# A change to a kernel

A Trainium2 kernel in raw Bass. Each change is traced through the code before it is run; then its result is given, and at the end why.

## The inputs

From the reference program:

~~~python
D_MODEL = 1024
BATCH = 1
SEQ = 256
DEPTH = 2
DEC_BATCH = 8
DEC_SEQ = 8
PAST_LEN = 2048
PAGE_SIZE = 128
MIX_WIDTH = D_MODEL
A_WIDTH = MIX_WIDTH // 2
B_WIDTH = MIX_WIDTH - A_WIDTH
CHUNK_A = 128
A_HEADS = 4
A_HEAD_DIM = A_WIDTH // A_HEADS
B_EXPAND = 128
B_HEADS = B_WIDTH // B_EXPAND
B_DK = B_EXPAND
B_DV = B_WIDTH // B_HEADS
B_QK = B_HEADS * B_DK
CHUNK_B = 64
IN_COLS = 2 * A_WIDTH + 2 * B_QK + 2 * B_WIDTH
SPLITS = [A_WIDTH, 2 * A_WIDTH, 2 * A_WIDTH + B_QK, 2 * A_WIDTH + 2 * B_QK, 2 * A_WIDTH + 2 * B_QK + B_WIDTH]
D_FF = 2816
N_EXPERTS = 8
TOP_K = 2
N_DENSE = (DEPTH + 1) // 2
N_MOE = DEPTH // 2
ALPHA = (2.0 * DEPTH) ** 0.25
BETA = (8.0 * DEPTH) ** -0.25
LN_EPS = 1e-5
RMS_EPS = 1e-6
kernel_name = "hymba_gmlp_hgrn2_deepnorm_adaln_moe_step"
_drawn_inputs = setup_inputs
def setup_inputs(seed: int = 0) -> dict:
    key = jax.random.key(seed)
    ks = jax.random.split(key, 32)
    def nrm(k, shape, scale):
        return jax.random.normal(k, shape, jnp.float32) * scale
    d = D_MODEL
    gate_offset = jnp.concatenate([jnp.zeros((2 * d,), jnp.float32), jnp.ones((d,), jnp.float32),
                                   jnp.zeros((2 * d,), jnp.float32), jnp.ones((d,), jnp.float32)])
    return {
        'x_prompt': nrm(ks[0], (BATCH, SEQ, d), 1.0),
        'x_sample': nrm(ks[1], (DEC_BATCH, DEC_SEQ, d), 1.0),
        'state_hgrn': nrm(ks[2], (DEPTH, DEC_BATCH, B_HEADS, B_DK, B_DV), 0.5),
        'c_prompt': nrm(ks[3], (BATCH, d), 1.0),
        'c_sample': nrm(ks[4], (DEC_BATCH, d), 1.0),
        'w_ada': nrm(ks[5], (DEPTH, d, 6 * d), 0.2 * d ** -0.5),
        'b_ada': nrm(ks[6], (DEPTH, 6 * d), 0.02) + gate_offset,
        'w_in': nrm(ks[7], (DEPTH, d, IN_COLS), d ** -0.5),
        'w_out': nrm(ks[8], (DEPTH, MIX_WIDTH, d), BETA * MIX_WIDTH ** -0.5),
        'a_ln_w': 1.0 + nrm(ks[9], (DEPTH, A_WIDTH), 0.02),
        'a_ln_b': nrm(ks[10], (DEPTH, A_WIDTH), 0.02),
        'a_ws': nrm(ks[11], (DEPTH, A_HEADS, CHUNK_A, CHUNK_A), CHUNK_A ** -0.5),
        'a_bs': 1.0 + nrm(ks[12], (DEPTH, A_HEADS, CHUNK_A), 0.02),
        'lb_logits': nrm(ks[13], (DEPTH, B_QK), 0.5),
        'b_norm_w': 1.0 + nrm(ks[14], (DEPTH, B_DV), 0.02),
        'ln1_w': 1.0 + nrm(ks[15], (DEPTH, d), 0.02),
        'ln1_b': nrm(ks[16], (DEPTH, d), 0.02),
        'ln2_w': 1.0 + nrm(ks[17], (DEPTH, d), 0.02),
        'ln2_b': nrm(ks[18], (DEPTH, d), 0.02),
        'w_ff_gate': nrm(ks[19], (N_DENSE, d, D_FF), d ** -0.5),
        'w_ff_up': nrm(ks[20], (N_DENSE, d, D_FF), d ** -0.5),
        'w_ff_down': nrm(ks[21], (N_DENSE, D_FF, d), BETA * D_FF ** -0.5),
        'w_router': nrm(ks[22], (N_MOE, d, N_EXPERTS), d ** -0.5),
        'e_gate': nrm(ks[23], (N_MOE, N_EXPERTS, d, D_FF), d ** -0.5),
        'e_up': nrm(ks[24], (N_MOE, N_EXPERTS, d, D_FF), d ** -0.5),
        'e_down': nrm(ks[25], (N_MOE, N_EXPERTS, D_FF, d), BETA * D_FF ** -0.5),
    }
def setup_inputs(seed=0):
    import zlib
    import numpy as np
    out = dict(_drawn_inputs(seed))
    spreads = {}
    factors = {'a_ln_w': 8.018, 'a_ln_b': 8.204, 'a_bs': 4.836, 'b_norm_w': 6.038}
    for name, (base, spread) in spreads.items():
        noise = np.random.default_rng([zlib.crc32(name.encode()), seed]).standard_normal(out[name].shape)
        drawn = base * np.exp(spread * noise) if base else spread * noise
        out[name] = __import__('jax').numpy.asarray(drawn.astype(out[name].dtype))
    for name, factor in factors.items():
        out[name] = (out[name] * factor).astype(out[name].dtype)
    return out
~~~

## The kernel

This version passes the check below. Parts that the changes do not touch are left out, as marked.

~~~python
from contextlib import ExitStack
import concourse.bass as bass
from concourse import mybir
ALU = mybir.AluOpType
ACT = mybir.ActivationFunctionType
AX = mybir.AxisListType
F32 = mybir.dt.float32
F32R = mybir.dt.float32r
I32 = mybir.dt.int32
P = 128
class Signal:
    def __init__(self, sem, per=1, base=0):
        self.sem, self.per, self.base = sem, per, base
    def at(self, turn, i=0):
        return turn * self.per + (self.base + i + 1)
def hybrid_trunk(nc, x_prompt, x_sample, state_hgrn, c_prompt, c_sample, w_ada, b_ada, w_in, w_out,
# ... lines 17 to 19 left out
    D = x_prompt.shape[2]
# ... lines 21 to 23 left out
    T = TP + TS
    DEPTH = w_ada.shape[0]
    KD = D // P
    H = a_ws.shape[1]
    AW = H * P
    NE = w_router.shape[2]
    DFF = w_ff_gate.shape[2]
# ... lines 31 to 35 left out
    NT = len(TILES)
    CW = 256
    SLOT = KD * CW
    NFC = DFF // CW
# ... lines 40 to 42 left out
    WIN_ORDER = [6, 7, 4, 5, 8, 9, 2, 3, 0, 1, 10, 11]
# ... lines 44 to 47 left out
    RAW, SPL = 4, 3
# ... lines 49 to 52 left out
    MOE_ORDER = [("gate", 0), ("up", 0)]
# ... lines 54 to 56 left out
    NMC = len(MOE_ORDER)
# ... lines 58 to 66 left out
    for n, key in enumerate(stream):
# ... lines 68 to 72 left out
    NSPLIT = len(split_index)
    SKIP = -NMC % (RAW * SPL)
    assert (NMC + SKIP) % RAW == 0 and NMC % SPL == 0
    MOE_RAW0 = len(stream)
    with ExitStack() as ctx:
        def sb(name, shape, dt=F32, c=ctx):
            return c.enter_context(nc.sbuf_tensor(name, shape, dt))
        def signal(name, per=1, base=0):
            return Signal(ctx.enter_context(nc.semaphore(name)), per, base)
        raw = sb("raw_ring", [P, RAW, SLOT])
        w_hi = sb("w_hi", [P, SPL, SLOT], F32R)
        w_lo = sb("w_lo", [P, SPL, SLOT], F32R)
# ... lines 85 to 87 left out
        ident = sb("ident", [P, P])
        ones = sb("ones", [P, P])
        before = sb("before", [P, P])
# ... lines 91 to 116 left out
            S = sb("S", [P, H, T], c=c1)
# ... lines 118 to 131 left out
        with ExitStack() as c2:
            hf = sb("hf", [P, KD, T], c=c2)
            accT = sb("accT", [P, KD, T], c=c2)
            tok_hi = sb("tok_hi", [P, NT, D], F32R, c=c2)
            tok_lo = sb("tok_lo", [P, NT, D], F32R, c=c2)
            G = sb("G", [P, NT, NE, P], F32R, c=c2)
            GT = sb("GT", [P, NE, T], F32R, c=c2)
            y_hi = sb("y_hi", [P, D], F32R, c=c2)
            y_lo = sb("y_lo", [P, D], F32R, c=c2)
            sil = sb("sil", [P, 2 * T], c=c2)
            aa = sb("aa", [P, 2 * T], c=c2)
# ... lines 143 to 145 left out
            wslot = sb("wslot", [P, NE], c=c2)
            cnt = sb("cnt", [P, 16], c=c2)
            rounds_i = sb("rounds_i", [P, 1], I32, c=c2)
            yf = hf[:, 0:4, :].rearrange("p k t -> p (k t)")[:, 0:D]
            xg_hi, xg_lo = (a[:].rearrange("p k t -> p (k t)")[:, 0:KD * P].rearrange("p (k t) -> p k t", k=KD)
                            for a in (act_hi, act_lo))
            aT_hi, aT_lo = (a[:].rearrange("p k t -> p (k t)")[:, KD * P:KD * P + 2 * P]
# ... lines 153 to 159 left out
        bank = [ctx.enter_context(nc.psum_tensor(f"bank{i}", [P, 512], F32)) for i in range(8)]
# ... lines 161 to 168 left out
        raw_in = [signal(f"raw_in{i}") for i in range(RAW)]
        hi_ready = signal("hi_ready")
        lo_ready = signal("lo_ready")
# ... lines 172 to 245 left out
        GT_mm = signal("GT_mm", NE)
        GT_read = signal("GT_read", NE)
        wsl_mm = signal("wsl_mm")
        wsl_ready = signal("wsl_ready")
        gx_mm = signal("gx_mm", 2)
        xg_hi_ready = signal("xg_hi_ready", 2)
        xg_lo_ready = signal("xg_lo_ready", 2)
        eg_mm = signal("eg_mm", NFC)
        eg_read = signal("eg_read", NFC)
        eu_mm = signal("eu_mm", NFC)
        ea_ready = signal("ea_ready", NFC)
        eT_mm = signal("eT_mm", NFC)
        ea_hi = signal("ea_hi", NFC)
        ea_lo = signal("ea_lo", NFC)
        ed_mm = signal("ed_mm", NFC)
# ... lines 261 to 264 left out
        sc_read = signal("sc_read", KD, base=1)
# ... lines 266 to 283 left out
        def slot_as(buf, s, kind):
            if kind == "down":
                return buf[:, s, :].rearrange("p (j n) -> p j n", n=D)
            return buf[:, s, :].rearrange("p (k n) -> p k n", n=CW)
        def moe_raw(j):
            step = SKIP + j
            s = (MOE_RAW0 + step) % RAW
            use = sum(1 for i in range(j) if (MOE_RAW0 + SKIP + i) % RAW == s)
            per = sum(1 for i in range(NMC) if (MOE_RAW0 + SKIP + i) % RAW == s)
            return s, use, per
        RAW_USES = [sum(1 for n in range(MOE_RAW0) if n % RAW == s) for s in range(RAW)]
        @block.sync
        def _(sp):
# ... lines 297 to 306 left out
            for n, key in enumerate(stream):
                if n >= RAW:
# ... lines 309 to 311 left out
                    else:
                        sp.wait_ge(lo_ready.sem, split_index[old] + 1)
                sp.dma_start(slot_as(raw, n % RAW, key[0]), chunk_source(*key)).then_inc(raw_in[n % RAW].sem, 16)
            sp.wait_ge(rounds_ready.sem, 1)
            rounds = sp.value_load(rounds_i[0:1, 0:1], min_val=1, max_val=NT)
            with sp.Fori(0, rounds) as rd:
                with sp.Fori(0, NE) as e:
                    it = sp.snap(rd * NE + e)
                    for j, (kind, c) in enumerate(MOE_ORDER):
# ... lines 321 to 325 left out
                        sp.wait_ge(lo_ready.sem, it * NMC + (NSPLIT + old + 1))
# ... lines 327 to 329 left out
                        sp.dma_start(slot_as(raw, s, kind), w).then_inc(raw_in[s].sem, 16)
# ... lines 331 to 402 left out
        def loaded(eng, n):
            eng.wait_ge(raw_in[n % RAW].sem, 16 * (n // RAW + 1))
        def chunk_end(key):
            kind, l, c = key
            if kind == "win":
                w = WIN_ORDER.index(c)
                tiles = sum(NT if WIN_ORDER[v] // 2 in (1, 4) else 2 for v in range(w + 1))
                return proj.sem, proj.at(l, tiles - 1)
            if kind == "wout":
                return wo_mm.sem, wo_mm.at(l, 2 * c + 1)
            if kind == "gate":
                return g_mm.sem, g_mm.at(c, 1)
            if kind == "up":
                return u_mm.sem, u_mm.at(c, 1)
            return d_mm.sem, d_mm.at(c, KD - 1)
        def moe_end(j, it):
            kind, c = MOE_ORDER[j]
            s_ = {"gate": eg_mm, "up": eu_mm, "down": ed_mm}[kind]
            return s_.sem, s_.at(it, c)
# ... lines 422 to 427 stand in the diff
        def _(pe):
            def split_mm(out, xh, xl, wh, wl, start, stop, w_moves=False):
                if w_moves:
                    pe.matmul(out, xh, wh, start=start, stop=False)
                    pe.matmul(out, xh, wl, start=False, stop=False)
                    return pe.matmul(out, xl, wh, start=False, stop=stop)
                pe.matmul(out, wh, xh, start=start, stop=False)
                pe.matmul(out, wh, xl, start=False, stop=False)
                return pe.matmul(out, wl, xh, start=False, stop=stop)
            def ada(l, c):
                n = stream.index(("ada", l, c))
                loaded(pe, n)
# ... lines 440 to 445 left out
                w = slot_as(raw, n % RAW, "ada")
# ... lines 447 to 452 left out
            def split_chunk(key):
                i = split_index[key]
                pe.wait_ge(lo_ready.sem, i + 1)
                return [slot_as(b, i % SPL, key[0]) for b in (w_hi, w_lo)]
            n_proj = [0]
            def win(l, w):
                wh, wl = split_chunk(("win", l, WIN_ORDER[w]))
# ... lines 460 to 462 left out
                for m in range(NT if tok else 2):
# ... lines 464 to 466 left out
                    for kk in range(KD):
# ... lines 468 to 471 left out
                        else:
                            cols = slice(m * P, (m + 1) * P)
# ... lines 474 to 518 left out
            for l in range(DEPTH):
# ... lines 520 to 605 left out
                for c in range(NWO):
                    wh, wl = split_chunk(("wout", l, c))
                    for m in range(2):
# ... lines 609 to 611 left out
                        cols = slice(m * P, (m + 1) * P)
# ... lines 613 to 619 left out
                if l == 0:
                    for kind, c in FFN_ORDER:
                        wh, wl = split_chunk((kind, 0, c))
# ... lines 623 to 636 left out
                        done, read, b0 = (g_mm, g_read, 1) if kind == "gate" else (u_mm, a_ready, 3)
                        for m in range(2):
                            if c:
                                pe.wait_ge(read.sem, read.at(c - 1, m))
# ... lines 641 to 644 left out
                            last.then_inc(done.sem, 1)
                    layer_norm(l, 1)
            pe.wait_ge(h_ready.sem, h_ready.at(DEPTH - 1, 3))
            for t, t0, n in VTILES:
                for kk in range(KD):
                    last = pe.matmul(bank[5][0:n, t * NE:(t + 1) * NE], hf[:, kk, t0:t0 + n], w_rt[:, kk, :],
# ... lines 651 to 653 left out
            for t, t0, n in VTILES:
                for half in range(2):
                    if i >= 4:
                        pe.wait_ge(h2_lo.sem, i - 3)
                    for kk in range(4):
                        last = pe.transpose(bank[1 + i % 4][0:n, kk * P:(kk + 1) * P], hf[:, 4 * half + kk, t0:t0 + n],
                                            ident[:])
# ... lines 661 to 663 left out
            for t, t0, n in VTILES:
                for u in range(t):
                    pe.matmul(bank[6][0:n, t * NE:(t + 1) * NE], ones[:, 0:n], sel[:, u, :], start=(u == 0), stop=False)
                pe.matmul(bank[6][0:n, t * NE:(t + 1) * NE], before[0:n, 0:n], sel[0:n, t, :], start=(t == 0), stop=True)
            for t, t0, n in VTILES:
                last = pe.matmul(bank[6][:, NT * NE:(NT + 1) * NE], ones[0:n, :], sel[0:n, t, :],
# ... lines 670 to 672 left out
            pe.wait_ge(rounds_ready.sem, 1)
            rounds = pe.value_load(rounds_i[0:1, 0:1], min_val=1, max_val=NT)
            with pe.Fori(0, rounds) as rd:
                pe.wait_ge(G_ready.sem, G_ready.at(rd))
                for e in range(NE):
                    if e >= 2:
                        pe.wait_ge(GT_read.sem, GT_read.at(rd, e - 2))
                    for t, t0, n in VTILES:
                        last = pe.transpose(bank[3 + e % 2][:, t0:t0 + n], G[0:n, t, e, :].bitcast(F32), ident[0:n, 0:n])
                    last.then_inc(GT_mm.sem, 1)
                for e in range(NE):
                    for t, t0, n in VTILES:
# ... lines 685 to 748 stand in the diff
            for t, t0, n in VTILES:
                for half in range(2):
                    if i >= 4:
                        pe.wait_ge(out_read.sem, i - 3)
                    for kk in range(4):
                        last = pe.transpose(bank[1 + i % 4][0:n, kk * P:(kk + 1) * P], xT[:, 4 * half + kk, t0:t0 + n],
                                            ident[:])
                    last.then_inc(out_T.sem, 1)
                    i += 1
        @block.scalar
        def _(act):
            links = [0]
# ... lines 761 to 764 left out
            done = [0]
            def make_hi(upto):
                while done[0] <= min(upto, NSPLIT - 1):
                    i = done[0]
                    loaded(act, stream.index(split_keys[i]))
                    if i >= SPL:
                        act.wait_ge(*chunk_end(split_keys[i - SPL]))
                    act.activation(w_hi[:, i % SPL, :], raw[:, place[split_keys[i]], :], ACT.Copy).then_inc(hi_ready.sem, 1)
                    done[0] += 1
            def halves(src, ready, ready_at, sig, sig_l, dst):
                for a in range(2):
                    act.wait_ge(ready.sem, ready_at(a))
                    act.activation(dst[:, 4 * a:4 * a + 4, :], src[:, 4 * a:4 * a + 4, :], ACT.Copy).then_inc(sig.sem, 1)
            def layer_norm(l, i):
                act.wait_ge(mean_mm.sem, mean_mm.at(l, i))
                act.activation(nmean[:], bank[7][:, 0:T], ACT.Copy, scale=-1.0 / D).then_inc(mean_ready.sem, 1)
# ... lines 781 to 789 left out
            act.activation(crow[:], crow[:], ACT.Silu).then_inc(crow_silu.sem, 1)
# ... lines 791 to 793 left out
            for l in range(DEPTH):
                halves(hmix, h_ready, lambda a: h_ready.at(l, a), h_hi, l, act_hi)
                base = split_index[("win", l, WIN_ORDER[0])]
                for w in range(NWIN):
# ... lines 798 to 813 left out
                    if w == 1:
                        act.wait_ge(ws_T.sem, ws_T.at(l, 0))
                        act.activation(wsT[:].rearrange("p h t -> p (h t)"), bank[7][:, :], ACT.Copy).then_inc(ws_read.sem, 1)
# ... lines 817 to 832 left out
                for t, t0, n in VTILES:
                    act.wait_ge(kd_T.sem, kd_T.at(l, t))
                    act.activation(kd[0:n, t, :], bank[3 + t][0:n, :], ACT.Copy).then_inc(kd_ready.sem, 1)
                act.wait_ge(sp_mm.sem, sp_mm.at(l, 0))
                act.activation(stp[:].rearrange("p h v -> p (h v)"), bank[6][:, :], ACT.Copy).then_inc(sp_ready.sem, 1)
                act.wait_ge(mx_read.sem, mx_read.at(l, 2))
                act.activation(act_hi[:, 0:H, :], ug[:, 0:H, :], ACT.Copy).then_inc(mix_hi.sem, 1)
                for h in range(H):
                    act.wait_ge(o_mm.sem, o_mm.at(l, h))
                    act.activation(Z[:, h, :], bank[1 + h % 2][:, 0:T], ACT.Copy)
# ... lines 843 to 847 left out
                act.activation(act_hi[:, H:2 * H, :], ug[:, H:2 * H, :], ACT.Copy).then_inc(mix_hi.sem, 1)
# ... lines 849 to 852 left out
                if l == 0:
                    at = {key: split_index[(key[0], 0, key[1])] for key in FFN_ORDER}
                    for c in range(NFC):
                        make_hi(at[("gate", c)] + 2)
                        for m in range(2):
# ... lines 858 to 860 left out
                            act.activation(sil[:, m * T:(m + 1) * T], bank[1 + m][:, 0:T], ACT.Silu).then_inc(g_read.sem, 1)
                        make_hi(at[("up", c)] + 2)
                        act.wait_ge(a_ready.sem, a_ready.at(c, 1))
                        if c:
                            act.wait_ge(d_mm.sem, d_mm.at(c - 1, KD - 1))
                        act.activation(dT_hi.rearrange("p j t -> p (j t)"), aa[:, :], ACT.Copy).then_inc(a_hi.sem, 1)
                    make_hi(at[("down", NFC - 1)] + 2)
                    layer_norm(l, 1)
            act.wait_ge(rt_sub.sem, 1)
            act.activation(lg[:, 1], lg[:, 1], ACT.Exp).then_inc(rt_exp.sem, 1)
            for i, (t, half) in enumerate((t, half) for t in range(NT) for half in range(2)):
                n = TILES[t][1]
                act.wait_ge(h2_T.sem, i + 1)
# ... lines 874 to 922 stand in the diff
                act.wait_ge(out_T.sem, i + 1)
                act.activation(xtok[0:n, t, 512 * half:512 * half + 512], bank[1 + i % 4][0:n, :], ACT.Copy).then_inc(out_read.sem, 1)
        @block.vector
        def _(dve):
            links = [0]
            def link(ins):
                links[0] += 1
                ins.then_inc(dve_link.sem, 1)
                dve.wait_ge(dve_link.sem, links[0])
            done = [0]
            def make_lo(upto):
                while done[0] <= min(upto, NSPLIT - 1):
                    i = done[0]
                    dve.wait_ge(hi_ready.sem, i + 1)
                    dve.tensor_tensor(w_lo[:, i % SPL, :], raw[:, place[split_keys[i]], :],
                                      w_hi[:, i % SPL, :].bitcast(F32), ALU.subtract).then_inc(lo_ready.sem, 1)
                    done[0] += 1
# ... lines 940 to 943 left out
            def modulate(l, i, out):
                sh, sc = 3 * KD * i, 3 * KD * i + KD
                for a in range(2):
                    ks = slice(4 * a, 4 * a + 4)
                    link(dve.tensor_tensor(samples(out[:, ks, TP:T]), samples(xT[:, ks, TP:T]), per_seq(sc + 4 * a, 4), ALU.mult))
                    dve.tensor_tensor(samples(out[:, ks, TP:T]), samples(out[:, ks, TP:T]), per_seq(sh + 4 * a, 4), ALU.add)
                    for kk in range(4 * a, 4 * a + 4):
                        last = dve.tensor_scalar(out[:, kk, 0:TP], xT[:, kk, 0:TP], modT[:, sc + kk, 0:1],
                                                 modT[:, sh + kk, 0:1], ALU.mult, ALU.add)
                    last.then_inc(h_ready.sem, 1)
                for a in range(2):
                    ks = slice(4 * a, 4 * a + 4)
                    dve.wait_ge(h_hi.sem, h_hi.at(l, 2 * i + a))
                    dve.tensor_tensor(act_lo[:, ks, :], out[:, ks, :], act_hi[:, ks, :].bitcast(F32),
                                      ALU.subtract).then_inc(h_lo.sem, 1)
                link(dve.tensor_scalar(xT[:], xT[:], ALPHA, None, ALU.mult))
            def layer_norm(l, i):
                nm = nmean[:].unsqueeze(1).to_broadcast([P, KD, T])
                dve.wait_ge(mean_ready.sem, mean_ready.at(l, i))
                dve.tensor_tensor(xT[:], xT[:], nm, ALU.add).then_inc(zc_ready.sem, 1)
# ... lines 964 to 972 left out
            def modulation(l, part):
                a, b = (0, 2 * KD) if part == 0 else (2 * KD, NM)
                dve.wait_ge(ada_used.sem, ada_index[("ada", l, (b * P) // CW - 1)] + 1)
# ... lines 976 to 981 left out
            def add_channels(l):
# ... lines 983 to 986 left out
                dve.tensor_tensor(xT[:, :, TP:T], xT[:, :, TP:T], hf[:, :, TP:T], ALU.add).then_inc(z_ready.sem, 1)
# ... lines 988 to 1011 left out
            for l in range(DEPTH):
# ... lines 1013 to 1016 left out
                for w in range(NWIN):
                    make_lo(min(base + w + 2, base + NWIN - 1))
                    if w == 2:
# ... lines 1020 to 1024 left out
                        dve.tensor_scalar(k[:], fe[:], -1.0, 1.0, ALU.mult, ALU.add).then_inc(fg_ready.sem, 1)
# ... lines 1026 to 1032 left out
                    if w == 4:
                        dve.wait_ge(ws_T.sem, ws_T.at(l, 1))
                        dve.tensor_tensor(wsS[:], bank[7][0:TS, 0:H * TS].rearrange("p (h t) -> p h t", h=H),
                                          same_seq[:].unsqueeze(1).to_broadcast([TS, H, TS]), ALU.mult).then_inc(ws_read.sem, 1)
                    def blocks(ap, n, hb):
                        return ap[:, :, 0:n].rearrange("p h (b j) -> p h b j", j=2 * hb)
                    if w >= 4 and w - 4 < NL - 1:
# ... lines 1040 to 1047 left out
                        dve.tensor_tensor(d4[:, :, :, hb:2 * hb], b4[:, :, :, hb:2 * hb], mid, ALU.subtract).then_inc(D_ready.sem, 1)
# ... lines 1049 to 1054 left out
                        dve.tensor_tensor(z4[:, :, :, hb:2 * hb], e4[:, :, :, hb:2 * hb], blocks(q, n, hb)[:, :, :, hb:2 * hb],
                                          ALU.mult).then_inc(Z_ready.sem, 1)
# ... lines 1057 to 1098 left out
                dve.tensor_tensor(k[:], k[:], D_[:], ALU.mult).then_inc(qk_ready.sem, 1)
                for t, t0, n in VTILES:
                    dve.wait_ge(mx_mm.sem, mx_mm.at(l, t))
                    dve.tensor_tensor(ug[:, 0:H, t0:t0 + n], ug[:, 0:H, t0:t0 + n],
                                      bank[6 + t % 2][:, 0:H * n].rearrange("p (h t) -> p h t", h=H), ALU.mult).then_inc(mx_read.sem, 1)
                if l == 0:
                    modulation(0, 1)
                for h in range(H):
# ... lines 1107 to 1109 left out
                    dve.tensor_tensor(iexp, itok[0:TS, 2, hs].unsqueeze(1).to_broadcast([TS, NB, P]),
                                      in_seq[:].unsqueeze(2).to_broadcast([TS, NB, P]), ALU.mult).then_inc(ix_ready.sem, 1)
                    if h == 0:
                        dve.wait_ge(mix_hi.sem, mix_hi.at(l, 0))
                        dve.tensor_tensor(act_lo[:, 0:H, :], ug[:, 0:H, :], act_hi[:, 0:H, :].bitcast(F32),
                                          ALU.subtract).then_inc(mix_lo.sem, 1)
# ... lines 1116 to 1133 left out
                dve.tensor_tensor(act_lo[:, H:2 * H, :], ug[:, H:2 * H, :], act_hi[:, H:2 * H, :].bitcast(F32),
                                  ALU.subtract).then_inc(mix_lo.sem, 1)
# ... lines 1136 to 1142 left out
                for m in range(KD):
# ... lines 1144 to 1148 left out
                    dve.tensor_tensor(tmp.rearrange("p (b s) -> p b s", s=DS), b[:, TP:T].rearrange("p (b s) -> p b s", s=DS),
                                      modT[:, gt + m, 1:NC].unsqueeze(2).to_broadcast([P, NB, DS]), ALU.mult).then_inc(wo_read.sem, 1)
# ... lines 1151 to 1157 left out
                if l == 0:
                    at = {key: split_index[(key[0], 0, key[1])] for key in FFN_ORDER}
                    def gather_down(c):
                        make_lo(at[("down", c)] + 2)
                        for m in range(KD):
# ... lines 1163 to 1165 left out
                            if c == 0:
                                dve.tensor_copy(accT[:, m, :], b).then_inc(d_read.sem, 1)
                            else:
                                dve.wait_ge(d_read.sem, i - KD + 1)
                                dve.tensor_tensor(accT[:, m, :], accT[:, m, :], b, ALU.add).then_inc(d_read.sem, 1)
                    for c in range(NFC):
# ... lines 1172 to 1174 left out
                        for m in range(2):
# ... lines 1176 to 1179 left out
                            dve.tensor_tensor(aa[:, m * T:(m + 1) * T], sil[:, m * T:(m + 1) * T], bank[3 + m][:, 0:T],
                                              ALU.mult).then_inc(a_ready.sem, 1)
                        dve.wait_ge(a_hi.sem, a_hi.at(c))
                        dve.tensor_tensor(dT_lo.rearrange("p j t -> p (j t)"), aa[:, :],
                                          dT_hi.rearrange("p j t -> p (j t)").bitcast(F32), ALU.subtract).then_inc(a_lo.sem, 1)
                    gather_down(NFC - 1)
                    dve.wait_ge(d_read.sem, KD * NFC)
# ... lines 1187 to 1196 left out
            dve.tensor_tensor(lg[:, 1], lg[:, 0], over_e(0), ALU.subtract).then_inc(rt_sub.sem, 1)
            for i, (t, half) in enumerate((t, half) for t in range(NT) for half in range(2)):
                n = TILES[t][1]
                cols = slice(512 * half, 512 * half + 512)
                dve.wait_ge(h2_hi.sem, i + 1)
                dve.tensor_tensor(tok_lo[0:n, t, cols], bank[1 + i % 4][0:n, :], tok_hi[0:n, t, cols].bitcast(F32),
                                  ALU.subtract).then_inc(h2_lo.sem, 1)
# ... lines 1204 to 1206 left out
            link(dve.tensor_tensor(lg[:, 1], lg[:, 1], over_e(2), ALU.mult))
            for t in range(NT):
                mine = lg[:, 1, t, :].unsqueeze(2).to_broadcast([P, NE, NE])
                other = lg[:, 1, t, :].unsqueeze(1).to_broadcast([P, NE, NE])
                dve.tensor_tensor(cmp[:, 0, t], other, mine, ALU.is_gt)
                link(dve.tensor_tensor(cmp[:, 1, t], other, mine, ALU.is_equal))
                link(dve.tensor_tensor(cmp[:, 1, t], cmp[:, 1, t], lower_e[:], ALU.mult))
                link(dve.tensor_tensor(cmp[:, 0, t], cmp[:, 0, t], cmp[:, 1, t], ALU.add))
                link(dve.tensor_reduce(lg[:, 2, t, :], cmp[:, 0, t], AX.X, ALU.add))
            dve.tensor_scalar(sel, lg[:, 2], TOP_K - 0.5, None, ALU.is_lt).then_inc(sel_ready.sem, 1)
            dve.wait_ge(sel_ready.sem, 1)
            link(dve.tensor_tensor(lg[:, 4], lg[:, 1], sel, ALU.mult))
            link(dve.tensor_reduce(red[:, 3, :], lg[:, 4], AX.X, ALU.add))
            link(dve.reciprocal(red[:, 4, :], red[:, 3, :]))
            link(dve.tensor_tensor(comb, lg[:, 4], over_e(4), ALU.mult))
            dve.wait_ge(pos_mm.sem, 1)
            link(dve.tensor_copy(cnt[:, 0:NE], bank[6][:, NT * NE:(NT + 1) * NE]))
            link(dve.tensor_reduce(cnt[:, 8:9], cnt[:, 0:NE], AX.X, ALU.max))
            link(dve.tensor_scalar(cnt[:, 9:10], cnt[:, 8:9], P + 0.5, 1.0, ALU.is_gt, ALU.add))
            link(dve.tensor_scalar(cnt[:, 10:11], cnt[:, 8:9], 2 * P + 0.5, None, ALU.is_gt))
            link(dve.tensor_tensor(cnt[:, 11:12], cnt[:, 9:10], cnt[:, 10:11], ALU.add))
            dve.tensor_copy(rounds_i[:], cnt[:, 11:12]).then_inc(rounds_ready.sem, 1)
            for t, t0, n in VTILES:
                last = dve.scalar_tensor_tensor(posm[0:n, t, :], bank[6][0:n, t * NE:(t + 1) * NE], 1.0, sel[0:n, t, :],
                                                ALU.add, ALU.mult)
            link(last)
            for t, t0, n in VTILES:
                last = dve.tensor_scalar(posm[0:n, t, :], posm[0:n, t, :], -1.0, None, ALU.add)
            link(last)
            dve.memset(accT[:], 0.0).then_inc(sc_read.sem, 1)
            dve.wait_ge(rounds_ready.sem, 1)
            rounds = dve.value_load(rounds_i[0:1, 0:1], min_val=1, max_val=NT)
            with dve.Fori(0, rounds) as rd:
                dve.wait_ge(sc_read.sem, rd * (NE * KD) + 1)
                for e in range(NE):
                    for t, t0, n in VTILES:
                        last = dve.tensor_scalar(G[0:n, t, e, :], col_iota[0:n, :], posm[0:n, t, e:e + 1], None, ALU.is_equal)
                last.then_inc(G_ready.sem, 1)
                dve.wait_ge(G_ready.sem, G_ready.at(rd))
                for t, t0, n in VTILES:
# ... lines 1247 to 1299 stand in the diff
_INS = ['x_prompt', 'x_sample', 'state_hgrn', 'c_prompt', 'c_sample', 'w_ada', 'b_ada', 'w_in', 'w_out', 'a_ln_w', 'a_ln_b',
        'a_ws', 'a_bs', 'lb_logits', 'b_norm_w', 'ln1_w', 'ln1_b', 'ln2_w', 'ln2_b', 'w_ff_gate', 'w_ff_up', 'w_ff_down',
        'w_router', 'e_gate', 'e_up', 'e_down']
_OUTS = [((1, 256, 1024), 'float32'), ((8, 8, 1024), 'float32'), ((2, 1, 4, 128, 128), 'float32'),
         ((2, 8, 4, 128, 128), 'float32'), ((2, 1, 128, 512), 'float32'), ((2, 8, 8, 512), 'float32')]
def kernel(**inputs):
    import numpy as _np
    import concourse.bacc as _bacc
    from concourse import mybir as _mybir
    from concourse.bass_utils import run_bass_kernel_spmd as _run
    nc = _bacc.Bacc("TRN2", target_bir_lowering=False, num_devices=1)
    arrays, args = {}, []
    for name in _INS:
        a = _np.ascontiguousarray(inputs[name])
        arrays[f"in_{name}_dram"] = a
        args.append(nc.dram_tensor(f"in_{name}_dram", a.shape, _mybir.dt.from_np(a.dtype), kind="ExternalInput").ap())
    for i, (shape, dtype) in enumerate(_OUTS):
        dt = _mybir.dt.from_np(_np.dtype(dtype))
        args.append(nc.dram_tensor(f"out_{i}_dram", shape, dt, kind="ExternalOutput").ap())
# ... lines 1319 to 1321 left out
~~~

## The check

Each version is built for the chip and then run in the instruction-level simulator with its race detector on. The run must end, and the outputs must be finite and agree with the reference within bounds. A version can fail by a data race, a semaphore race, a deadlock, NaN or inf, wrong values, a read of memory that it has not written, or a refusal by the build. The simulator fills memory that was never written with NaN and refuses most reads of bytes that still belong to an earlier tile.

## Change 1, to the kernel above

~~~diff
--- before.py
+++ after.py
@@ -422,6 +422,7 @@
         split_keys = [key for key in stream if key[0] != "ada"]
         sel, comb, posm = lg[:, 3], lg[:, 5], lg[:, 6]
         TOP_K = 2
+        GX_BANKS, SC_BANKS = (0, 4), (7, 2, 0, 4)
         NROWS, NFIRST = 7 * DEPTH + 5, 2 * NT + 1
         VTILES = [(0, 0, P), (1, P, P), (2, TP, TS)]
         @block.tensor
@@ -685,64 +686,83 @@
                         last = pe.matmul(bank[5][:, e:e + 1], G[0:n, t, e, :].bitcast(F32), comb[0:n, t, e:e + 1],
                                          start=(t == 0), stop=(t == NT - 1))
                 last.then_inc(wsl_mm.sem, 1)
-                with pe.Fori(0, NE) as e:
-                    it = pe.snap(rd * NE + e)
-                    def weights(j):
-                        pe.wait_ge(lo_ready.sem, it * NMC + (NSPLIT + j + 1))
-                        return [slot_as(b, (NSPLIT + j) % SPL, MOE_ORDER[j][0]) for b in (w_hi, w_lo)]
-                    pe.wait_ge(sc_read.sem, it * KD + 1)
+                def turn(it, c):
+                    pe.wait_ge(ea_ready.sem, ea_ready.at(it, c))
+                    if c:
+                        pe.wait_ge(ea_lo.sem, ea_lo.at(it, c - 1))
+                    for j in range(2):
+                        last = pe.transpose(bank[7][:, j * P:(j + 1) * P],
+                                            aa[:, c % 2 * CW + j * P:c % 2 * CW + (j + 1) * P], ident[:])
+                    last.then_inc(eT_mm.sem, 1)
+                def gather(e):
+                    slots = slice(e, e + 1) if isinstance(e, int) else bass.ds(e, 1)
                     for half in range(2):
                         for kk in range(4):
                             f0 = (4 * half + kk) * P
-                            out = bank[(7, 0)[half]][:, kk * P:(kk + 1) * P]
+                            out = bank[GX_BANKS[half]][:, kk * P:(kk + 1) * P]
                             for i, part in enumerate((tok_hi, tok_lo)):
                                 for t, t0, n in VTILES:
                                     last = pe.matmul(out, part[0:n, t, f0:f0 + P],
-                                                     G[0:n, t, bass.ds(e, 1), :].rearrange("p o s -> p (o s)"),
+                                                     G[0:n, t, slots, :].rearrange("p o s -> p (o s)"),
                                                      start=(i == 0 and t == 0), stop=(i == 1 and t == NT - 1))
                         last.then_inc(gx_mm.sem, 1)
-                    def turn(c):
-                        pe.wait_ge(ea_ready.sem, ea_ready.at(it, c))
-                        if c:
-                            pe.wait_ge(ea_lo.sem, ea_lo.at(it, c - 1))
-                        for j in range(2):
-                            last = pe.transpose(bank[7][:, j * P:(j + 1) * P],
-                                                aa[:, c % 2 * CW + j * P:c % 2 * CW + (j + 1) * P], ident[:])
-                        last.then_inc(eT_mm.sem, 1)
-                    for j, (kind, c) in enumerate(MOE_ORDER):
-                        if kind == "down":
-                            if c == NFC - 1:
-                                turn(c)
-                            wh, wl = weights(j)
-                            pe.wait_ge(ea_lo.sem, ea_lo.at(it, c))
-                            for i in range(2):
-                                for half in range(2):
-                                    cols = slice(512 * half, 512 * half + 512)
-                                    last = split_mm(bank[5 + half][:, :], aT_hi[:, i, :], aT_lo[:, i, :],
-                                                    wh[:, i, cols], wl[:, i, cols], c == 0 and i == 0,
-                                                    c == NFC - 1 and i == 1, w_moves=True)
-                            last.then_inc(ed_mm.sem, 1)
-                            continue
+                def chunk(it, j):
+                    kind, c = MOE_ORDER[j]
+                    pe.wait_ge(lo_ready.sem, it * NMC + (NSPLIT + j + 1))
+                    wh, wl = [slot_as(b, (NSPLIT + j) % SPL, kind) for b in (w_hi, w_lo)]
+                    if kind == "down":
+                        pe.wait_ge(ea_lo.sem, ea_lo.at(it, c))
+                        for i in range(2):
+                            for half in range(2):
+                                cols = slice(512 * half, 512 * half + 512)
+                                last = split_mm(bank[5 + half][:, :], aT_hi[:, i, :], aT_lo[:, i, :],
+                                                wh[:, i, cols], wl[:, i, cols], c == 0 and i == 0,
+                                                c == NFC - 1 and i == 1, w_moves=True)
+                        last.then_inc(ed_mm.sem, 1)
+                        return
+                    done, read, b0 = (eg_mm, eg_read, 1) if kind == "gate" else (eu_mm, ea_ready, 3)
+                    if j == 0:
+                        pe.wait_ge(xg_lo_ready.sem, xg_lo_ready.at(it, 1))
+                    if (kind, c) == ("gate", 1):
+                        pe.wait_ge(sc_read.sem, it * KD + 1)
+                    if c >= 2:
+                        pe.wait_ge(read.sem, read.at(it, c - 2))
+                    for kk in range(KD):
+                        last = split_mm(bank[b0 + c % 2][:, 0:CW], xg_hi[:, kk, :], xg_lo[:, kk, :],
+                                        wh[:, kk, :], wl[:, kk, :], kk == 0, kk == KD - 1, w_moves=True)
+                    last.then_inc(done.sem, 1)
+                def rest_of(it, following):
+                    for j in range(1, NMC):
+                        kind, c = MOE_ORDER[j]
                         if kind == "up" and c:
-                            turn(c - 1)
-                        wh, wl = weights(j)
-                        done, read, b0 = (eg_mm, eg_read, 1) if kind == "gate" else (eu_mm, ea_ready, 3)
-                        if j == 0:
-                            pe.wait_ge(xg_lo_ready.sem, xg_lo_ready.at(it, 1))
-                        if c >= 2:
-                            pe.wait_ge(read.sem, read.at(it, c - 2))
-                        for kk in range(KD):
-                            last = split_mm(bank[b0 + c % 2][:, 0:CW], xg_hi[:, kk, :], xg_lo[:, kk, :],
-                                            wh[:, kk, :], wl[:, kk, :], kk == 0, kk == KD - 1, w_moves=True)
-                        last.then_inc(done.sem, 1)
+                            turn(it, c - 1)
+                        if j == NMC - 1:
+                            turn(it, c)
+                            if following is not None:
+                                gather(following)
+                        chunk(it, j)
+                def scatter(it, e):
+                    slots = slice(e, e + 1) if isinstance(e, int) else bass.ds(e, 1)
+                    to_tok = GT[:, slots, :].rearrange("p o t -> p (o t)")
                     for m in range(KD):
                         pe.wait_ge(yw_lo.sem, yw_lo.at(it, m // 4))
-                        if m >= 2:
-                            pe.wait_ge(sc_read.sem, sc_read.at(it, m - 2))
-                        out = bank[(7, 0)[m % 2]][:, 0:T]
-                        to_tok = GT[:, bass.ds(e, 1), :].rearrange("p o t -> p (o t)")
+                        if m >= 4:
+                            pe.wait_ge(sc_read.sem, sc_read.at(it, m - 4))
+                        out = bank[SC_BANKS[m % 4]][:, 0:T]
                         pe.matmul(out, y_hi[:, m * P:(m + 1) * P], to_tok, start=True, stop=False)
                         pe.matmul(out, y_lo[:, m * P:(m + 1) * P], to_tok, start=False, stop=True).then_inc(sc_mm.sem, 1)
+                first = pe.snap(rd * NE)
+                gather(0)
+                chunk(first, 0)
+                with pe.Fori(0, NE - 1) as e:
+                    it = pe.snap(rd * NE + e)
+                    following = pe.snap(rd * NE + e + 1)
+                    rest_of(it, pe.snap(e + 1))
+                    chunk(following, 0)
+                    scatter(it, e)
+                it = pe.snap(rd * NE + (NE - 1))
+                rest_of(it, None)
+                scatter(it, NE - 1)
             layer_norm(DEPTH - 1, 1)
             pe.wait_ge(x_ready.sem, x_ready.at(DEPTH - 1, 1))
             i = 0
@@ -874,49 +894,66 @@
                 act.activation(tok_hi[0:n, t, 512 * half:512 * half + 512], bank[1 + i % 4][0:n, :], ACT.Copy).then_inc(h2_hi.sem, 1)
             act.wait_ge(rounds_ready.sem, 1)
             rounds = act.value_load(rounds_i[0:1, 0:1], min_val=1, max_val=NT)
+            at_e = {key: j for j, key in enumerate(MOE_ORDER)}
             with act.Fori(0, rounds) as rd:
                 for e in range(NE):
                     act.wait_ge(GT_mm.sem, GT_mm.at(rd, e))
                     act.activation(GT[:, e, :], bank[3 + e % 2][:, 0:T], ACT.Copy).then_inc(GT_read.sem, 1)
-                with act.Fori(0, NE) as e:
-                    it = act.snap(rd * NE + e)
-                    act.wait_ge(sc_read.sem, it * KD + 1)
-                    done_e = [0]
-                    def expert_hi(upto):
-                        while done_e[0] <= min(upto, NMC - 1):
-                            j = done_e[0]
-                            s, use, per = moe_raw(j)
-                            act.wait_ge(raw_in[s].sem, it * (16 * per) + 16 * (RAW_USES[s] + use + 1))
-                            if j >= SPL:
-                                act.wait_ge(*moe_end(j - SPL, it))
-                            act.activation(w_hi[:, (NSPLIT + j) % SPL, :], raw[:, s, :], ACT.Copy).then_inc(hi_ready.sem, 1)
-                            done_e[0] += 1
-                    at = {key: j for j, key in enumerate(MOE_ORDER)}
-                    expert_hi(1)
+                def expert_hi(it, first, upto, wrap=False):
+                    for j in range(first, upto + 1):
+                        s, use, per = moe_raw(j)
+                        act.wait_ge(raw_in[s].sem, it * (16 * per) + 16 * (RAW_USES[s] + use + 1))
+                        if j >= SPL:
+                            act.wait_ge(*moe_end(j - SPL, it))
+                        elif wrap is not None:
+                            act.wait_ge(*moe_end(NMC + j - SPL, wrap))
+                        act.activation(w_hi[:, (NSPLIT + j) % SPL, :], raw[:, s, :], ACT.Copy).then_inc(hi_ready.sem, 1)
+                def tokens(it):
                     for half in range(2):
                         act.wait_ge(gx_mm.sem, gx_mm.at(it, half))
                         act.activation(xg_hi[:, 4 * half:4 * half + 4, :].rearrange("p k s -> p (k s)"),
-                                       bank[(7, 0)[half]][:, :], ACT.Copy).then_inc(xg_hi_ready.sem, 1)
-                    def silu(c):
-                        expert_hi(at[("gate", c)] + 2)
-                        act.wait_ge(eg_mm.sem, eg_mm.at(it, c))
-                        if c >= 2:
-                            act.wait_ge(ea_ready.sem, ea_ready.at(it, c - 2))
-                        act.activation(sil[:, c % 2 * CW:(c % 2 + 1) * CW], bank[1 + c % 2][:, 0:CW], ACT.Silu).then_inc(eg_read.sem, 1)
-                    silu(0)
-                    for c in range(NFC):
-                        if c + 1 < NFC:
-                            silu(c + 1)
+                                       bank[GX_BANKS[half]][:, :], ACT.Copy).then_inc(xg_hi_ready.sem, 1)
+                def silu(it, c):
+                    act.wait_ge(eg_mm.sem, eg_mm.at(it, c))
+                    if c >= 2:
+                        act.wait_ge(ea_ready.sem, ea_ready.at(it, c - 2))
+                    act.activation(sil[:, c % 2 * CW:(c % 2 + 1) * CW], bank[1 + c % 2][:, 0:CW], ACT.Silu).then_inc(eg_read.sem, 1)
+                def turned(it, c):
+                    act.wait_ge(eT_mm.sem, eT_mm.at(it, c))
+                    if c:
+                        act.wait_ge(ed_mm.sem, ed_mm.at(it, c - 1))
+                    act.activation(aT_hi.rearrange("p j s -> p (j s)"), bank[7][:, 0:CW], ACT.Copy).then_inc(ea_hi.sem, 1)
+                def expert(it, following):
+                    silu(it, 0)
+                    done_e = SPL
+                    for c in range(NFC - 1):
+                        upto = min(at_e[("gate", c + 1)] + 2, NMC - 1)
+                        expert_hi(it, done_e, upto)
+                        done_e = upto + 1
+                        silu(it, c + 1)
                         if c == NFC - 2:
-                            expert_hi(NMC - 1)
-                        act.wait_ge(eT_mm.sem, eT_mm.at(it, c))
-                        if c:
-                            act.wait_ge(ed_mm.sem, ed_mm.at(it, c - 1))
-                        act.activation(aT_hi.rearrange("p j s -> p (j s)"), bank[7][:, 0:CW], ACT.Copy).then_inc(ea_hi.sem, 1)
+                            expert_hi(it, done_e, NMC - 1)
+                        turned(it, c)
+                    if following is not None:
+                        expert_hi(following, 0, 0, wrap=it)
+                    turned(it, NFC - 1)
+                    if following is not None:
+                        expert_hi(following, 1, 1, wrap=it)
+                        tokens(following)
                     for half in range(2):
                         act.wait_ge(y_read.sem, y_read.at(it, half))
                         act.activation(y_hi[:, 512 * half:512 * half + 512], yf[:, 512 * half:512 * half + 512],
                                        ACT.Copy).then_inc(yw_hi.sem, 1)
+                    if following is not None:
+                        expert_hi(following, 2, 2, wrap=it)
+                first = act.snap(rd * NE)
+                act.wait_ge(sc_read.sem, first * KD)
+                expert_hi(first, 0, SPL - 1, wrap=None)
+                tokens(first)
+                with act.Fori(0, NE - 1) as e:
+                    it = act.snap(rd * NE + e)
+                    expert(it, act.snap(rd * NE + e + 1))
+                expert(act.snap(rd * NE + (NE - 1)), None)
             layer_norm(DEPTH - 1, 1)
             for i, (t, half) in enumerate((t, half) for t in range(NT) for half in range(2)):
                 n = TILES[t][1]
@@ -1247,53 +1284,70 @@
                     last = dve.tensor_scalar(posm[0:n, t, :], posm[0:n, t, :], -float(P), None, ALU.add)
                 dve.wait_ge(wsl_mm.sem, wsl_mm.at(rd))
                 dve.tensor_copy(wslot[:], bank[5][:, 0:NE]).then_inc(wsl_ready.sem, 1)
-                with dve.Fori(0, NE) as e:
-                    it = dve.snap(rd * NE + e)
-                    done_e = [0]
-                    def expert_lo(upto):
-                        while done_e[0] <= min(upto, NMC - 1):
-                            j = done_e[0]
-                            s = moe_raw(j)[0]
-                            dve.wait_ge(hi_ready.sem, it * NMC + (NSPLIT + j + 1))
-                            dve.tensor_tensor(w_lo[:, (NSPLIT + j) % SPL, :], raw[:, s, :],
-                                              w_hi[:, (NSPLIT + j) % SPL, :].bitcast(F32), ALU.subtract).then_inc(lo_ready.sem, 1)
-                            done_e[0] += 1
-                    at_e = {key: j for j, key in enumerate(MOE_ORDER)}
-                    dve.wait_ge(sc_read.sem, it * KD + 1)
-                    expert_lo(1)
+                def expert_lo(it, first, upto):
+                    for j in range(first, upto + 1):
+                        s = moe_raw(j)[0]
+                        dve.wait_ge(hi_ready.sem, it * NMC + (NSPLIT + j + 1))
+                        dve.tensor_tensor(w_lo[:, (NSPLIT + j) % SPL, :], raw[:, s, :],
+                                          w_hi[:, (NSPLIT + j) % SPL, :].bitcast(F32), ALU.subtract).then_inc(lo_ready.sem, 1)
+                def tokens(it):
                     for half in range(2):
                         dve.wait_ge(xg_hi_ready.sem, xg_hi_ready.at(it, half))
                         ks = slice(4 * half, 4 * half + 4)
-                        dve.tensor_tensor(xg_lo[:, ks, :].rearrange("p k s -> p (k s)"), bank[(7, 0)[half]][:, :],
+                        dve.tensor_tensor(xg_lo[:, ks, :].rearrange("p k s -> p (k s)"), bank[GX_BANKS[half]][:, :],
                                           xg_hi[:, ks, :].rearrange("p k s -> p (k s)").bitcast(F32),
                                           ALU.subtract).then_inc(xg_lo_ready.sem, 1)
-                    def gated(c):
-                        expert_lo(at_e[("up", c)] + 2)
-                        dve.wait_ge(eu_mm.sem, eu_mm.at(it, c))
-                        dve.wait_ge(eg_read.sem, eg_read.at(it, c))
-                        if c >= 2:
-                            dve.wait_ge(eT_mm.sem, eT_mm.at(it, c - 2))
-                        cs = slice(c % 2 * CW, (c % 2 + 1) * CW)
-                        dve.tensor_tensor(aa[:, cs], sil[:, cs], bank[3 + c % 2][:, 0:CW], ALU.mult).then_inc(ea_ready.sem, 1)
-                    gated(0)
-                    for c in range(NFC):
-                        dve.wait_ge(ea_hi.sem, ea_hi.at(it, c))
-                        dve.tensor_tensor(aT_lo.rearrange("p j s -> p (j s)"), bank[7][:, 0:CW],
-                                          aT_hi.rearrange("p j s -> p (j s)").bitcast(F32), ALU.subtract).then_inc(ea_lo.sem, 1)
-                        if c + 1 < NFC:
-                            gated(c + 1)
-                    dve.wait_ge(wsl_ready.sem, wsl_ready.at(rd))
+                def gated(it, c):
+                    dve.wait_ge(eu_mm.sem, eu_mm.at(it, c))
+                    dve.wait_ge(eg_read.sem, eg_read.at(it, c))
+                    if c >= 2:
+                        dve.wait_ge(eT_mm.sem, eT_mm.at(it, c - 2))
+                    cs = slice(c % 2 * CW, (c % 2 + 1) * CW)
+                    dve.tensor_tensor(aa[:, cs], sil[:, cs], bank[3 + c % 2][:, 0:CW], ALU.mult).then_inc(ea_ready.sem, 1)
+                def turned(it, c):
+                    dve.wait_ge(ea_hi.sem, ea_hi.at(it, c))
+                    dve.tensor_tensor(aT_lo.rearrange("p j s -> p (j s)"), bank[7][:, 0:CW],
+                                      aT_hi.rearrange("p j s -> p (j s)").bitcast(F32), ALU.subtract).then_inc(ea_lo.sem, 1)
+                def expert(it, following):
+                    gated(it, 0)
+                    for c in range(NFC - 1):
+                        expert_lo(it, 3 * c + 3, 3 * c + 4)
+                        turned(it, c)
+                        expert_lo(it, 3 * c + 5, min(3 * c + 5, NMC - 1))
+                        gated(it, c + 1)
+                    if following is not None:
+                        expert_lo(following, 0, 0)
+                    turned(it, NFC - 1)
+                    if following is not None:
+                        expert_lo(following, 1, 1)
+                        tokens(following)
                     dve.wait_ge(ed_mm.sem, ed_mm.at(it, NFC - 1))
+                def add_up(it, e, following):
+                    col = slice(e, e + 1) if isinstance(e, int) else bass.ds(e, 1)
                     for half in range(2):
-                        dve.tensor_scalar(yf[:, 512 * half:512 * half + 512], bank[5 + half][:, :], wslot[:, bass.ds(e, 1)],
+                        dve.tensor_scalar(yf[:, 512 * half:512 * half + 512], bank[5 + half][:, :], wslot[:, col],
                                           None, ALU.mult).then_inc(y_read.sem, 1)
                     for half in range(2):
                         cols = slice(512 * half, 512 * half + 512)
                         dve.wait_ge(yw_hi.sem, yw_hi.at(it, half))
                         dve.tensor_tensor(y_lo[:, cols], yf[:, cols], y_hi[:, cols].bitcast(F32), ALU.subtract).then_inc(yw_lo.sem, 1)
+                    if following is not None:
+                        expert_lo(following, 2, 2)
                     for m in range(KD):
                         dve.wait_ge(sc_mm.sem, sc_mm.at(it, m))
-                        dve.tensor_tensor(accT[:, m, :], accT[:, m, :], bank[(7, 0)[m % 2]][:, 0:T], ALU.add).then_inc(sc_read.sem, 1)
+                        dve.tensor_tensor(accT[:, m, :], accT[:, m, :], bank[SC_BANKS[m % 4]][:, 0:T], ALU.add).then_inc(sc_read.sem, 1)
+                first = dve.snap(rd * NE)
+                expert_lo(first, 0, SPL - 1)
+                tokens(first)
+                dve.wait_ge(wsl_ready.sem, wsl_ready.at(rd))
+                with dve.Fori(0, NE - 1) as e:
+                    it = dve.snap(rd * NE + e)
+                    following = dve.snap(rd * NE + e + 1)
+                    expert(it, following)
+                    add_up(it, e, following)
+                it = dve.snap(rd * NE + (NE - 1))
+                expert(it, None)
+                add_up(it, NE - 1, None)
             dve.wait_ge(sc_read.sem, rounds * (NE * KD) + 1)
             add_channels(DEPTH - 1)
             layer_norm(DEPTH - 1, 1)
~~~

### Trace

1. Hunks in order.
 - Constants: `GX_BANKS = (0, 4)`, `SC_BANKS = (7, 2, 0, 4)`.
 - PE: the expert loop is peeled. `gather(0)` and `chunk(first, 0)` come first, then seven looped trips with the next expert's gather and gate 0 pulled forward, then a last trip. The wait `sc_read >= it*KD+1` moves to gate 1. Scatter rotates over four banks.
 - ACT: same peel. `wrap` waits guard `w_hi`, and the opening wait becomes `sc_read >= first*KD`.
 - DVE: same peel. `expert_lo` takes explicit ranges, tokens come from banks 0 and 4, and `wslot` takes a static or dynamic column.

2. Chunk numbering. Lines 54 to 56 are left out. The `ea_lo` wait of a down, and `turn(c-1)` before up c, require down c-1 after up c. With NFC = 11 the ranges fit gate c = 3c-1, up c = 3c, down c-1 = 3c+1 and last down = 32, so NMC = 33. On DVE, trip c=0 does 3, 4, 5; trip c=9 does 30, 31, 32. The opening 0..2 completes 33. ACT does 0..2, then up to gate(c+1)+2: 4, 7, ..., 31, then 32. Both count 33 per expert, so the `hi_ready` and `lo_ready` formulas hold.

3. Does `wrap` protect `w_hi`? Next expert's j=0 waits `moe_end(30)`, `eu_mm` of c=10. j=1 waits `ed_mm` of c=9, and j=2 waits `ed_mm` of c=10. The slots repeat because 33 % 3 = 0. For the opening of round 0, `rounds_ready` follows the DVE gathering of all dense downs. In round 1, `sc_read >= 64` is reached only after expert 7's products were used by scatter, so its downs are finished. Closed.

4. Can the overlap deadlock? Tail of a looped trip: PE runs `turn(10)`, `gather(following)`, chunk 32. ACT runs hi(next 0), `turned(10)`, hi(next 1), tokens, then waits for `y_read`. DVE runs lo(next 0), `turned(10)`, lo(next 1), tokens, then waits for `ed_mm`. Chunk 32 needs lo 32, done at c=9, and `ea_lo(10)`, done in `turned(10)`; neither needs chunk 32. hi(next 1) waits for down 9, which PE issues before chunk 32. hi(next 2) follows the `y_hi` copies, whose inputs depend on down 10. PE `chunk(following, 0)` needs lo(next 0) and `xg_lo_ready`, both ahead of the y work. No cycle appears in the printed waits.

5. Banks in a middle trip, it=3. Gather writes 0 and 4. Bank 4 last held up 9, read by `gated(9)`. `turn(it, 10)` waits `ea_ready(10)`, which is later in DVE order, so that is closed. Bank 0 last held scatter m=6 of expert 2, and gate 1's wait for 3*8+1 = 25 covers all eight reads. Gate 0 of the next expert writes bank 1; gate 10's read there precedes `ea_ready(10)`. Scatter in 7, 2, 0, 4 follows `xg_lo_ready(following, 1)` for 0 and 4 and `yw_lo` for 7 and 2. For m >= 4 the wait is on m-4, the same bank. Gate 1 in bank 2, up 1 in bank 4 and turn 0 in bank 7 all come after the moved `sc_read` wait.

6. SBUF in the same trip. `xg_hi` is rewritten only after `gx_mm(following)`; the gather stands behind gate 10 and up 10 on PE, and the Trainium skill (TensorE page) says matmuls complete in program order. `y_hi` and `y_lo` are rewritten after DVE has waited for all eight `sc_mm`. `aT_hi` of the next expert waits for its own `eT_mm`, issued after chunk 32. Closed.

7. First trip, `gather(0)` at rd=0. Who used bank 4 last? The preamble does `pe.transpose(bank[3 + e % 2][:, t0:t0 + n], G[...])` for e = 0..7, so e=7 puts its transposes in bank 4. ACT reads them by `act.activation(GT[:, e, :], bank[3 + e % 2][:, 0:T], ...)` and then increments `GT_read`.

8. Does PE wait for that read? Its only such wait is `if e >= 2: pe.wait_ge(GT_read.sem, GT_read.at(rd, e - 2))`. At e=7 that is `GT_read.at(0, 5)` = 6. Nothing asks for 7 or 8. Next come 24 matmuls into bank 5, then `wsl_mm`, `pe.snap` and `gather(0)`. Half 0 issues 4*2*3 = 24 matmuls into bank 0; half 1 starts in `bank[4][:, 0:128]`. The preamble is printed from the `rounds_ready` wait to the diff hunk, so no unseen wait lies between.

9. Might another signal supply the order? The old `sc_read` wait at it=0 asked for the memset alone and carried nothing of ACT's GT copies, but the old gather wrote 7 and 0, and the old up chunks in 3 and 4 came after `xg_lo_ready(it, 1)`, which ACT reaches past the GT copies. In the new code that wait sits in `chunk(first, 0)`, after `gather(0)`. `G_ready` precedes the transposes. DVE's `wsl_ready` goes back to DVE. Thus ACT's read of bank 4, columns 0..319, for e=7 and PE's write of columns 0..511 have no edge between them.

10. Would timing hide it? ACT may finish during the 48 intervening matmuls, but that is time, not order. The Trainium skill (PSUM page) says a TensorE write and a ScalarE read of one bank and quadrant at once are a collision the hardware does not arbitrate; if the write came first, `GT[:, 7, :]` would also be wrong. Every round repeats the gap.

11. Remaining operands. `wslot[:, e:e+1]` is a legal [P,1] scalar. `bass.ds` on a snapped `e + 1` follows the existing pattern, with values 1..7 in range. No SBUF is added.

12. Weighing. The steady state is consistently ordered, and no deadlock or build refusal shows. The unordered pair on bank 4, ACT's e=7 GT read against `gather(0)` half 1, exists on every schedule and is met in the first round, so the race detector is expected to report a data race there.

Verdict before the run: it fails with a data race (chance of passing: 6 in 100).

### Result

The version failed with a data race.

~~~text
PsumBankConflict: PSUM bank conflict (core 0): PE WRITE(bank4) and the earlier Activation READ(bank4) both use PSUM bank 4, partitions 0-31, and nothing orders them: the earlier instruction is Activation instruction #256 and engine PE is only synchronized with Activation instructions through #254.
Prior Instruction I-8483 : ACT Activation wait:S[GT_mm]>=R[Activation_tmp_8480] out=[dt.float32r@GT_set+2240:[[2560, 128], [1, 320]]] in=[dt.float32@bank4_set:[[512, 128], [1, 320]], 0, 1, 0] func=ActivationFunctionType.Copy  update:S[GT_read]++1
Current Instruction I-5867 :  PE Matmult out=[dt.float32@bank4_set:[[512, 128], [1, 128]]] in=[dt.float32r@G_set:[[3072, 128], [1, 128]], dt.float32r@tok_hi_set+512:[[3072, 128], [1, 128]]] start_tensor_calc=True stop_tensor_calc=False tile_size=(128, 128) tile_position=(0, 0) 
~~~

## Trying a fix

Steps 7 to 9 found this fault: PE's Matmult into `bank4` is half 1 of `gather(0)`, and the earlier Activation read is the `GT[:, e, :]` copy for e = 7, instruction #256. PE is synchronized only through #254, e = 5. A wait on `GT_read` is missing.

~~~diff
--- before.py
+++ after.py
@@ -752,4 +752,5 @@
                         pe.matmul(out, y_hi[:, m * P:(m + 1) * P], to_tok, start=True, stop=False)
                         pe.matmul(out, y_lo[:, m * P:(m + 1) * P], to_tok, start=False, stop=True).then_inc(sc_mm.sem, 1)
+                pe.wait_ge(GT_read.sem, GT_read.at(rd, NE - 1))
                 first = pe.snap(rd * NE)
                 gather(0)
~~~

`GT_read.at(rd, NE - 1)` is `rd * NE + 8`, so PE starts the gather only after all eight copies of the round. ACT makes them waiting on `GT_mm` alone, which PE has already raised, so no cycle arises. Later increments of `GT_read` follow the next round's transposes and cannot disturb the count. The pulled-forward gathers follow `ea_ready(10)`. The remaining risk is a second fault in the peeled trips or in left-out lines that this race hid. Chance of passing: 88 in 100.

The patched version passed the check.

The pass confirms that the added `GT_read` wait orders the pair, and it shows no second fault; the patched version was not run on a chip. The patch cures the fault with real order and keeps the peeled pipeline. It gives up the overlap of half 0 of `gather(0)`, which writes bank 0, with ACT's last copies. The wait could also stand before half 1 of that first gather, where bank 4 is first written.

## Why change 1 failed

The deciding rule is from the Trainium skill's PSUM page: accesses by two engines to one bank and quadrant need an order, since an overlap raises a hardware error and gives wrong read data. Before the change, the first new write to bank 4 stood behind `xg_lo_ready.at(it, 1)`, which ACT's `xg_hi_ready` precedes, after all its GT copies. Whether the 48 intervening matmuls always outlast the copy is not run, so harm on a chip is possible but not shown.

The trace in hindsight. Steps 7 to 9 decided it, and they hold. The recount of step 10 holds too: 24 bank 5 matmuls (8*3) plus 24 for half 0 (4*2*3) make 48. Step 2 inferred `MOE_ORDER` and NMC = 33 from the ranges, since its lines are left out, and step 3's cover for round 0 leans on partly unprinted code. Step 3 also named the wrong chunks there: the dense part runs only under `if l == 0`, so the last chunks that PE takes from `w_hi` before the experts are the `wout` chunks of layer 1. PE takes those before the router matmuls on which `rounds_ready` depends, so its conclusion stands. The pass of the patched version supports steps 2 to 6 in the simulator: no deadlock, and the wrap waits and the steady-state banks in order.

To carry over. When a change moves a PSUM write to another bank or ahead of an old wait, check that the write is ordered after every earlier access to that bank by another engine, those of the preamble included. With a wait of the form e - 2, the last two reads remain uncovered after the loop.
